# A change to a kernel

A Trainium2 kernel in raw Bass. Each change is traced through the code before it is run; then its result is given, and at the end why.

## The inputs

From the reference program:

~~~python
D_MODEL = 2048
BATCH = 1
SEQ = 256
DEPTH = 1
DEC_BATCH = 8
DEC_SEQ = 1
PAST_LEN = 2048
PAGE_SIZE = 128
N_META = 16
S5_WIDTH = D_MODEL // 2
S5_GROUP_CH = 16
S5_GROUPS = S5_WIDTH // S5_GROUP_CH
S5_STATE = 64
HG_WIDTH = D_MODEL - S5_WIDTH
HG_HEAD_DIM = 128
HG_HEADS = HG_WIDTH // HG_HEAD_DIM
HG_CHUNK = 64
IN_WIDTH = S5_WIDTH + 4 * HG_WIDTH
N_EXPERT_GROUPS = 4
EXPERTS_PER_GROUP = 8
N_EXPERTS = N_EXPERT_GROUPS * EXPERTS_PER_GROUP
EXPERT_TOP_K = 2
EXPERT_HIDDEN = D_MODEL // 4
EPS = 1e-6
kernel_name = "hymba_s5_hgrn2_hmoe_step"
~~~

The reference program's inputs, by name, type and shape:

~~~text
x_prompt: float32 [1, 256, 2048]
x_sample: float32 [8, 1, 2048]
state_s5_re: float32 [1, 8, 64, 64]
state_s5_im: float32 [1, 8, 64, 64]
state_hgrn: float32 [1, 8, 8, 128, 128]
meta_tokens: float32 [16, 2048]
norm_mix: float32 [1, 2048]
w_in: float32 [1, 2048, 5120]
s5_A_re: float32 [1, 64, 64]
s5_A_im: float32 [1, 64, 64]
s5_log_step: float32 [1, 64]
s5_B_re: float32 [1, 64, 64, 16]
s5_B_im: float32 [1, 64, 64, 16]
s5_C_re: float32 [1, 64, 16, 64]
s5_C_im: float32 [1, 64, 16, 64]
s5_D: float32 [1, 1024]
s5_w_glu: float32 [1, 1024, 1024]
s5_b_glu: float32 [1, 1024]
s5_out_gain: float32 [1, 1024]
hg_lb_logits: float32 [2, 1024]
hg_out_gain: float32 [1, 1024]
w_out: float32 [1, 2048, 2048]
norm_ffn: float32 [1, 2048]
w_coarse: float32 [1, 2048, 4]
b_coarse: float32 [1, 4]
w_fine: float32 [1, 2048, 32]
b_fine: float32 [1, 32]
w_gate: float32 [1, 32, 2048, 512]
w_up: float32 [1, 32, 2048, 512]
w_down: float32 [1, 32, 512, 2048]
norm_final: float32 [2048]
~~~

## The kernel

This version passes the check below. Parts that the changes do not touch are left out, as marked.

~~~python
import math
from contextlib import ExitStack
import concourse.bass as bass
from concourse import mybir
F32 = mybir.dt.float32
I32 = mybir.dt.int32
U32 = mybir.dt.uint32
U8 = mybir.dt.uint8
ALU = mybir.AluOpType
ACT = mybir.ActivationFunctionType
AX = mybir.AxisListType
P = 128
# ... lines 13 to 19 left out
class Chain:
    def __init__(self, eng, sem):
        self.eng, self.sem, self.n = eng, sem, 0
    def add(self, ins):
        ins.then_inc(self.sem, 1)
        self.n += 1
    def settle(self):
        self.eng.wait_ge(self.sem, self.n)
    def link(self, ins):
        self.add(ins)
        self.settle()
def hymba_step(nc, t):
    SEQ, D = t["x_prompt"].shape[1:]
    NS = t["x_sample"].shape[0]
    NM = t["meta_tokens"].shape[0]
    TP = NM + SEQ
    T = TP + NS
    TT = [P, P, T - 2 * P]
    KD = D // P
    G5, P5, C5 = t["s5_B_re"].shape[1:]
    W5 = G5 * C5
    N5 = W5 // P
    NJ = G5 * P5 // P
    HG = t["hg_out_gain"].shape[1]
    NH = HG // P
    NE, _, FH = t["w_gate"].shape[1:]
    NG = t["w_coarse"].shape[2]
    EG = NE // NG
    KF = FH // P
    CB = 256
    CAP = 64
# ... lines 51 to 54 left out
    with ctx:
# ... lines 56 to 59 left out
        SLOT = KD * CB
        ring = sb("ring", [P, 6, SLOT])
        AR_N = 5 * N5 * T + KD * T + 2 * 33 * NJ + 8536
        arena = sb("arena", [P, AR_N])
        ident = sb("ident", [P, P])
        ones = sb("ones", [P, P])
# ... lines 66 to 71 left out
        lb, one_minus_lb, lb_tmp = sb("lb", [P, NH]), sb("one_minus_lb", [P, NH]), sb("lb_tmp", [P, 3, NH])
        parity = sb("parity", [P, 3])
        fs, ks, qs = (sb(n, [P, NH, NS]) for n in ("f_samples", "k_samples", "q_samples"))
        chunk_decay = [sb(f"chunk_decay{i}", [P, 2]) for i in range(2)]
        class Carver:
            def __init__(self, base, at):
                self.base, self.at = base, at
            def __call__(self, *shape):
                n = math.prod(shape)
                v = self.base[:, self.at:self.at + n]
                self.at += n
                if len(shape) > 1:
                    names = "abcd"[:len(shape)]
                    v = v.rearrange(f"p ({' '.join(names)}) -> p {' '.join(names)}",
                                    **{n_: s for n_, s in zip(names, shape)})
                return v
        upair = ring[:, 4:6, :].rearrange("p a n -> p (a n)")
        c = Carver(arena, 0)
        uT, gT = c(N5, T), c(NH, T)
        gT_at, x1_at = N5 * T, c.at
        qT, GT, kT = c(NH, T), c(NH, T), c(NH, T)
        xnT_at = c.at
        xnT = c(KD, T)
        tab_at = c.at
        turn_table = c(2, NJ, 33)
        rest_at = c.at
# ... lines 98 to 107 left out
        assert c.at == rest_at + 7168
        Zs, fin = c(2, NS, NJ), c(2, 1 + NS, NJ)
        rms5 = c(T)
        assert c.at <= AR_N
        LV = [64, 32, 16, 8, 4, 2, 1]
        LW = [TP if b <= 8 else 2 * P for b in LV]
        LO = [sum(LW[:i]) for i in range(len(LV))]
        c = Carver(arena, rest_at)
        QK = [c(sum(LW)), c(sum(LW))]
# ... lines 117 to 126 stand in the diff
        xraw = Carver(arena, x1_at)(3, D)
        c = Carver(upair, 0)
# ... lines 129 to 135 stand in the diff
        z_tmp = [c(NS, NJ), c(NS, NJ)]
        assert c.at <= 2 * SLOT
        c = Carver(arena, tab_at)
        iI, iJ, iX, iota_i = (c(P).bitcast(I32) for _ in range(4))
        mX, mG, mL = c(P), c(P), c(P)
        c = Carver(arena, x1_at)
        x1, wr = c(3, D), c(KD, NG + NE)
        assert c.at <= xnT_at
        xn2T = Carver(arena, xnT_at)(KD, T)
# ... lines 145 to 148 left out
        _, xg0, xg1 = c(D), c(D), c(D)
# ... lines 150 to 178 left out
        PB = [ctx.enter_context(nc.psum_tensor(f"bank{i}", [P, 512], F32)) for i in range(8)]
        xn_dram = nc.dram_tensor("xn_rows", [T, D], F32, kind="Internal").ap()
        y_dram = nc.dram_tensor("expert_rows", [2 * T, D], F32, kind="Internal").ap()
        V_MIX, V_FFN, V_D, V_BGLU, V_G5, V_LB0, V_LB1, V_GH = 0, KD, 32, 40, 48, 56, 64, 72
        def sems(names):
            return [sem(n) for n in names.split()]
        x_loaded, vec_loaded, s5_loaded, wr_loaded = sems("x_loaded vec_loaded s5_loaded wr_loaded")
        slot_loaded = [sem(f"slot_loaded{i}") for i in range(6)]
        pool_consts, dve_consts, act_step, dve_step, pool_step = sems("pool_consts dve_consts act_step dve_step pool_step")
        x_rms, xn_made, xt_done, xt_copied, vec_t, vec_copied = sems("x_rms xn_made xt_done xt_copied vec_t vec_copied")
        lb_in, lb_exp = sems("lb_in lb_exp")
# ... lines 190 to 196 stand in the diff
        diff_ready, exp_ready, qk_ready, att_done, att_read = sems("diff_ready exp_ready qk_ready att_done att_read")
        kgt_done, kgt_copied, st_done, st_ready, o_done, o_copied = sems("kgt_done kgt_copied st_done st_ready o_done o_copied")
        S0_loaded = [sem(f"S0_loaded{i}") for i in range(3)]
        S0_stored = [sem(f"S0_stored{i}") for i in range(3)]
        st_stored = [sem(f"st_stored{i}") for i in range(2)]
        S0_decayed, vb_done, S1_ready, os_done, samp_copied = sems("S0_decayed vb_done S1_ready os_done samp_copied")
        glu_done, glu_read, y5g_ready, sq_ready, ss_done, rt_ready, yT_ready = sems(
            "glu_done glu_read y5g_ready sq_ready ss_done rt_ready yT_ready")
        fin_t, fin_read, fin_stored = sems("fin_t fin_read fin_stored")
        x_again, out_done, x1_ready = sems("x_again out_done x1_ready")
        r_rms, r_rstd, xn2_ready, xn2_stored, xt2_done, xt2_copied = sems(
            "r_rms r_rstd xn2_ready xn2_stored xt2_done xt2_copied")
        logit_done, sm_in, sm_exp, route_ready, rank_done, lists_ready = sems(
            "logit_done sm_in sm_exp route_ready rank_done lists_ready")
        oh_ready, list_done, idx_ready, tr_done, xgT_ready, wait_carried = sems(
            "oh_ready list_done idx_ready tr_done xgT_ready wait_carried")
        gathered, scattered = ([sem(f"{n}{i}") for i in range(2)] for n in ("gathered", "scattered"))
        gate_up_done, act_ready, h_made, hT_done, hT_ready, down_done, rows_ready, rows_free = sems(
            "gate_up_done act_ready h_made hT_done hT_ready down_done rows_ready rows_free")
        moe_done, gfin_loaded, ysum_done, f_rms, out_ready, out_stored = sems(
            "moe_done gfin_loaded ysum_done f_rms out_ready out_stored")
# ... lines 218 to 231 stand in the diff
                return [(0, meta), (NM, prompt[0:P - NM])]
            if tile == 1:
                return [(0, prompt[P - NM:2 * P - NM])]
            return [(0, prompt[2 * P - NM:SEQ]), (LAST, sample)]
        def slot(s, k):
            return ring[:, s, :].rearrange("p (k n) -> p k n", k=k)
# ... lines 238 to 248 left out
        def _(sp):
            def load_gate_up(e, q):
                w = t["w_gate"] if q % 2 == 0 else t["w_up"]
                half = D // 2
                src = w[0][bass.ds(e, 1), (q // 2) * half:(q // 2 + 1) * half, :]
                sp.dma_start(slot(MOE_SLOT[q], KD // 2), src.rearrange("a (k p) n -> p (a k) n", p=P)) \
                    .then_inc(slot_loaded[MOE_SLOT[q]], 16)
            def load_down(e, s):
                half = FH // 2
                src = t["w_down"][0][bass.ds(e, 1), (s - 4) * half:(s - 3) * half, :]
                sp.dma_start(slot(s, KF // 2), src.rearrange("a (k p) n -> p (a k) n", p=P)) \
# ... lines 260 to 279 stand in the diff
            for tile in range(3):
                for at, rows in token_rows(tile):
                    sp.dma_start(xraw[at:at + rows.shape[0], tile, :], rows).then_inc(x_loaded, 16)
            for n in range(NW + PRE_SLOTS):
                pre_load(n)
            def load_S0(b):
                if b >= 3:
# ... lines 287 to 293 stand in the diff
            for b in range(NS):
                sp.wait_ge(S1_ready, b + 1)
                sp.dma_start(t["hgrn_sample"][0, b].rearrange("h k v -> k h v"), S0[b % 3]).then_inc(S0_stored[b % 3], 16)
                sp.wait_ge(st_ready, 3 * (b + 1))
# ... lines 298 to 311 stand in the diff
                sp.wait_ge(out_done, 2 * (NO - 3 + q))
                load_gate_up(0, q)
            def round_loads(R):
                with sp.Fori(1 if is_first(R) else 0, NE) as e:
                    x = e + R * NE
                    for q in range(4):
                        sp.wait_ge(gate_up_done, x * 2 + (q // 2 - 1))
                        load_gate_up(e, q)
                    for s in (4, 5):
                        sp.wait_ge(down_done, x * 2 + (s - 5))
                        load_down(e, s)
            run_rounds(sp, round_loads)
            sp.wait_ge(moe_done, 1)
            sp.dma_start(gfin, t["norm_final"].rearrange("(a n) -> a n", a=1).broadcast_to([P, D])).then_inc(gfin_loaded, 16)
            for tile in range(3):
                if tile == 2:
                    sp.wait_ge(ysum_done, 1)
# ... lines 329 to 333 left out
            for tile in range(3):
                sp.wait_ge(out_ready, tile + 1)
                if tile == 0:
                    sp.dma_start(y[0:P - NM, :], x1[NM:P, 0, :]).then_inc(out_stored, 16)
                elif tile == 1:
                    sp.dma_start(y[P - NM:2 * P - NM, :], x1[:, 1, :]).then_inc(out_stored, 16)
                else:
                    sp.dma_start(y[2 * P - NM:SEQ, :], x1[0:LAST, 2, :]).then_inc(out_stored, 16)
                    sp.dma_start(t["y_sample"][:, 0, :], x1[LAST:LAST + NS, 2, :]).then_inc(out_stored, 16)
            sp.wait_ge(out_stored, 64)
            for b in range(3):
                sp.wait_ge(S0_stored[b], 16 * len(range(b, NS, 3)))
            for b in range(2):
                sp.wait_ge(st_stored[b], 16 * NH // 2)
        @block.scalar
        def _(act):
            for name, at in (("norm_mix", V_MIX), ("norm_ffn", V_FFN), ("s5_D", V_D), ("s5_b_glu", V_BGLU),
                             ("s5_out_gain", V_G5), ("hg_lb_logits", V_LB0), ("hg_out_gain", V_GH)):
                rows = t[name].rearrange("a (k p) -> (a k) p", p=P)
                act.dma_start(vrow[at:at + rows.shape[0], :], rows).then_inc(vec_loaded, 16)
            act.dma_start(r5[0:NJ, 0, :], t["s5_A_re"].rearrange("a (j g) p -> (a j) (g p)", g=2)).then_inc(s5_loaded, 16)
            act.dma_start(r5[0:NJ, 1, :], t["s5_A_im"].rearrange("a (j g) p -> (a j) (g p)", g=2)).then_inc(s5_loaded, 16)
            act.dma_start(r5[0:NJ, 2, 0:2], t["s5_log_step"].rearrange("a (j g) -> (a j) g", g=2)).then_inc(s5_loaded, 16)
            for z, name in enumerate(("state_s5_re", "state_s5_im")):
                src = t[name][0].rearrange("(h b) (j g) p -> h b j (g p)", g=2, h=2)
                for half in range(2):
                    act.dma_start(h0row[:, z, half, :], src[half].rearrange("b j n -> (b j) n")).then_inc(s5_loaded, 16)
# ... lines 361 to 363 left out
            act.dma_start(bias36[:, 0:NG], t["b_coarse"].broadcast_to([P, NG])).then_inc(wr_loaded, 16)
            act.dma_start(bias36[:, NG:NG + NE], t["b_fine"].broadcast_to([P, NE])).then_inc(wr_loaded, 16)
            step = Chain(act, act_step)
            def token_rms(src, scratch, signal):
# ... lines 368 to 371 left out
                for tile in range(3):
                    n = TT[tile]
                    s = token_stats[0:n, tile:tile + 1]
                    nc.scalar.activation(s, s, ACT.Sqrt, bias=eps_col[0:n, :], scale=1.0 / D).then_inc(signal, 1)
# ... lines 376 to 379 left out
            nc.scalar.activation(r5[0:NJ, 2, 2:4], r5[0:NJ, 2, 0:2], ACT.Exp).then_inc(s5_exp, 1)
            act.wait_ge(s5_exp_in, 1)
            nc.scalar.activation(r5[0:NJ, 3, :], r5[0:NJ, 10, :], ACT.Exp).then_inc(s5_exp, 1)
            act.wait_ge(lb_in, 1)
            nc.scalar.activation(lb_tmp[:, 0:2, :], lb_tmp[:, 0:2, :], ACT.Exp).then_inc(lb_exp, 1)
            act.wait_ge(s5_sin_in, 1)
            nc.scalar.activation(r5[0:NJ, 6, :], r5[0:NJ, 4, :], ACT.Sin).then_inc(s5_sin, 1)
            nc.scalar.activation(r5[0:NJ, 7, :], r5[0:NJ, 5, :], ACT.Sin).then_inc(s5_sin, 1)
# ... lines 388 to 413 stand in the diff
            for n in range(NW):
                if STEPS[n] == ("f", 0):
# ... lines 416 to 431 stand in the diff
                nc.scalar.activation(QK[b], QK[b], ACT.Exp)
                if h >= 2:
                    act.wait_ge(o_done, h - 1)
                    act.wait_ge(st_ready, 3 * (h - 1))
                nc.scalar.activation(qG[b], GT[:, h, 0:TP], ACT.Exp)
                nc.scalar.activation(chunk_decay[b][:, :], GT[:, h, 2 * P - 1:TP:LAST], ACT.Exp)
                for c0, n in CHUNKS:
# ... lines 439 to 452 stand in the diff
            act.wait_ge(o_copied, NH)
            nc.scalar.activation(qT, kT, ACT.Square).then_inc(sq_ready, 1)
            act.wait_ge(ss_done, 1)
            nc.scalar.activation(rms5, PB[3][:, 0:T], ACT.Sqrt, bias=eps_col[:, :], scale=1.0 / W5).then_inc(rt_ready, 1)
            for h in range(NH):
                act.wait_ge(ss_done, h + 2)
                nc.scalar.activation(GT[:, h, :], PB[4 + h % 2][:, 0:T], ACT.Sqrt, bias=eps_col[:, :],
                                     scale=1.0 / P).then_inc(rt_ready, 1)
            for z in range(2):
                act.wait_ge(fin_t, z + 1)
                nc.scalar.activation(fin_rows[0:3 * NJ, z, :, :], PB[z][0:3 * NJ, 0:3 * P].rearrange("p (a n) -> p a n", a=3),
                                     ACT.Copy).then_inc(fin_read, 1)
            act.wait_ge(fin_read, 2)
            for z, (pn, sn) in enumerate((("s5_re_prompt", "s5_re_sample"), ("s5_im_prompt", "s5_im_sample"))):
                act.dma_start(t[pn][0, 0].rearrange("(j g) p -> j (g p)", g=2), fin_rows[0:NJ, z, 0, :]).then_inc(fin_stored, 16)
                rows = t[sn][0].rearrange("b (j g) p -> (b j) (g p)", g=2)
                act.dma_start(rows[0:2 * NJ], fin_rows[NJ:3 * NJ, z, 0, :]).then_inc(fin_stored, 16)
                act.dma_start(rows[2 * NJ:5 * NJ], fin_rows[0:3 * NJ, z, 1, :]).then_inc(fin_stored, 16)
# ... lines 471 to 476 stand in the diff
                n = TT[tile]
                nc.scalar.activation(xn_rows[0:n, tile, :], x1[0:n, tile, :], ACT.Copy,
                                     scale=token_stats[0:n, 3 + tile:4 + tile]).then_inc(xn2_ready, 1)
                act.wait_ge(xn2_ready, tile + 1)
# ... lines 481 to 485 left out
            nc.scalar.activation(chunk_decay[0][:, :], chunk_decay[0][:, :], ACT.Copy).then_inc(rows_ready, 1)
            def round_act(R):
                with act.Fori(0, NE // 2) as i:
                    for b in range(2):
# ... lines 490 to 493 left out
                        nc.scalar.activation(up[0:CAP, :], PB[b][CAP:P, :], ACT.Copy).then_inc(act_ready, 1)
# ... lines 495 to 501 left out
            for tile in range(3):
# ... lines 503 to 506 left out
                nc.scalar.activation(s, s, ACT.Sqrt, bias=eps_col[0:n, :], scale=1.0 / D).then_inc(f_rms, 1)
        @block.gpsimd
        def _(pool):
# ... lines 510 to 544 left out
            pool.wait_ge(y5_ready, N5)
            for h in range(NH):
                b = h % 2
                pool.wait_ge(G_ready, h + 1)
# ... lines 549 to 592 left out
        def _(pe):
# ... lines 594 to 596 left out
            def transpose_tokens(src, ready, done, copied):
                for tile in range(3):
                    n = TT[tile]
                    pe.wait_ge(ready, tile + 1)
                    for q in range(KD // 4):
                        unit = tile * (KD // 4) + q
                        if unit >= 4:
                            pe.wait_ge(copied, unit - 3)
                        for a in range(4):
                            k = 4 * q + a
                            ins = pe.transpose(PB[unit % 4][:, a * P:a * P + n], src[0:n, tile, k * P:(k + 1) * P],
# ... lines 608 to 614 stand in the diff
                pe.wait_ge(slot_loaded[s], 16 * (n // PRE_SLOTS + 1))
                if n == 0:
                    pe.wait_ge(xt_copied, 12)
                for b in range(2):
                    unit = 2 * n + b
# ... lines 620 to 637 stand in the diff
                if j % 4 == 0:
                    pe.wait_ge(proj_read, i + 1)
                if j >= 1:
                    pe.wait_ge(bu_read, j)
                else:
                    pe.wait_ge(mat_copied, 8)
                for z in range(2):
                    ins = pe.matmul(PB[4 + z][:, 0:T], BT[z][rows, i, :], uT[rows, i, :], start=True, stop=True)
                ins.then_inc(bu_done, 1)
            def y_of(j):
                i, a = j // 4, j % 4
                pe.wait_ge(h_ready, j + 1)
                if a == 0 and i >= 1:
                    pe.wait_ge(y5_ready, i)
# ... lines 652 to 655 left out
            def parameters(n):
                if n == 0:
# ... lines 658 to 662 left out
                    for z in range(2):
                        for half in range(2):
                            at = z * 2 * P + half * P
                            ins = pe.transpose(PB[6][:, at:at + P], h0row[:, z, half, :], ident[:, :])
                    ins.then_inc(par_t, 1)
                else:
                    pe.wait_ge(mat_ready, n)
                    pe.wait_ge(par_copied, 2)
                    for z in range(2):
                        for q in range(2):
                            bank = PB[4 + 2 * z + q]
                            if n == 2:
                                pe.wait_ge(mat_copied, 2 * z + q + 1)
                            for a in range(4):
                                i = 4 * q + a
                                src = BP[z][:, i, :] if n == 1 else CP[z][:, i].rearrange("p a b -> p (a b)")
# ... lines 679 to 697 stand in the diff
                if h >= 1:
                    pe.wait_ge(S1_ready, h)
                for z in range(2):
# ... lines 701 to 711 stand in the diff
                    ins = pe.matmul(PB[2][:, 0:T], slot(s, N5)[:, k, (h % 4) * P:(h % 4 + 1) * P], uT[:, k, :],
                                    start=(k == 0), stop=(k == N5 - 1))
                ins.then_inc(glu_done, 1)
                pe.wait_ge(qk_ready, h + 1)
                if h >= 1:
                    pe.wait_ge(kgt_copied, h)
                for q, (c0, n_) in enumerate(CHUNKS):
                    ins = pe.transpose(PB[7][0:n_, q * P:(q + 1) * P], kG[b][:, c0:c0 + n_], ident[:, :])
                ins.then_inc(kgt_done, 1)
                for l in range(8):
# ... lines 722 to 724 left out
                    bank = PB[4 + l % 2]
                    for c0, n_ in (CHUNKS if l >= 3 else CHUNKS[:2]):
                        if l < 7:
                            k_ = q_ = QK[b][:, LO[l] + c0:LO[l] + c0 + n_]
                        else:
# ... lines 730 to 735 stand in the diff
                for q, (c0, n_) in enumerate(CHUNKS):
                    ins = pe.matmul(PB[3][:, q * P:(q + 1) * P], kGt[b][0:n_, q, :], v_tok[0:n_, q, cols], start=True, stop=True)
                ins.then_inc(st_done, 1)
                pe.wait_ge(att_read, 8 * (h + 1))
# ... lines 740 to 742 left out
                for q, (c0, n_) in enumerate(CHUNKS):
# ... lines 744 to 749 left out
                for hd in range(NH):
                    at = 3 * P + hd * NS + h
                    ins = pe.matmul(PB[7][:, at:at + 1], S0[h % 3][:, hd, :], qs[:, hd, h:h + 1], start=True, stop=True)
                ins.then_inc(os_done, 1)
            for z in range(2):
                flat = fin[:, z].rearrange("p a b -> p (a b)")
                for a in range(3):
                    ins = pe.transpose(PB[z][0:3 * NJ, a * P:(a + 1) * P], flat[:, a * 3 * NJ:(a + 1) * 3 * NJ], ident[:, :])
                ins.then_inc(fin_t, 1)
            pe.wait_ge(sq_ready, 1)
            for i in range(N5):
                ins = pe.matmul(PB[3][:, 0:T], ones[:, :], sgT[:, i, :], start=(i == 0), stop=(i == N5 - 1))
            ins.then_inc(ss_done, 1)
            pe.wait_ge(sq_ready, 2)
            for h in range(NH):
                if h >= 2:
# ... lines 766 to 786 stand in the diff
            pe.wait_ge(xt2_copied, 12)
            pe.wait_ge(wr_loaded, 64)
            for tile in range(3):
                for k in range(KD):
                    at = tile * (NG + NE)
                    ins = pe.matmul(PB[6][0:TT[tile], at:at + NG + NE], xn2T[:, k, tile * P:tile * P + TT[tile]], wr[:, k, :],
                                    start=(k == 0), stop=(k == KD - 1))
            ins.then_inc(logit_done, 1)
            pe.wait_ge(route_ready, 1)
            for q in range(4):
                for tile in range(min(q + 1, 3)):
                    last = tile == min(q, 2)
# ... lines 799 to 815 left out
            def round_pe(R):
# ... lines 817 to 824 left out
                with pe.Fori(0, NE // 2) as i:
                    for b in range(2):
# ... lines 827 to 831 left out
                        for half in range(2):
                            sg_, su_ = MOE_SLOT[2 * half], MOE_SLOT[2 * half + 1]
                            pe.wait_ge(slot_loaded[sg_], x * 16 + 16 * (FILLS[sg_] + 1))
                            pe.wait_ge(slot_loaded[su_], x * 16 + 16 * (FILLS[su_] + 1))
# ... lines 836 to 852 left out
                        for half in range(2):
                            pe.wait_ge(slot_loaded[4 + half], x * 16 + 16)
                            for k in range(KF // 2):
                                f = half * (KF // 2) + k
                                for cc in range(4):
                                    at = (cc % 2) * CAP
# ... lines 859 to 864 left out
        def _(dve):
            step = Chain(dve, dve_step)
            TS, TTo, STT = nc.vector.tensor_scalar, nc.vector.tensor_tensor, nc.vector.scalar_tensor_tensor
# ... lines 868 to 881 left out
            def copy_transposed(dst, gain, done, copied):
                for tile in range(3):
                    n = TT[tile]
                    for q in range(KD // 4):
                        unit = tile * (KD // 4) + q
# ... lines 887 to 974 left out
            TS(ang_sin, ang_sin, 0.5, -0.5, ALU.min, ALU.max).then_inc(ang_ready, 1)
# ... lines 976 to 978 left out
            TS(ang_cos, ang_cos, 0.5, -0.5, ALU.min, ALU.max).then_inc(ang_ready, 1)
            fr, fi = (sc5[:, q, :].unsqueeze(2).broadcast_to([P, NJ, C5]) for q in (4, 5))
            for z in range(2):
# ... lines 982 to 992 left out
                step.settle()
            nc.vector.tensor_copy(parity[:, 2:3], parity[:, 1:2]).then_inc(mat_ready, 1)
            dve.wait_ge(table_ready, 2)
            for n in range(2):
                for z in range(2):
                    for q in range(2):
# ... lines 999 to 1004 stand in the diff
                cos, sin = turn[b][:, 0], turn[b][:, 1]
                dve.wait_ge(bu_done, j + 1)
                dve.wait_ge(turn_ready, j + 1)
                if j >= 2:
                    dve.wait_ge(h_used, j - 1)
                    dve.wait_ge(fin_copied, j - 1)
                if j >= 1:
                    dve.wait_ge(h_ready, j)
                step.add(TTo(M1[:, 0], re[:, 0:TP], cos, ALU.mult))
# ... lines 1014 to 1017 left out
                TTo(Hst[b][:, 1, TP:T], im[:, TP:T], Zs[:, 1, :, j], ALU.add).then_inc(bu_read, 1)
# ... lines 1019 to 1029 left out
                step.settle()
                TTo(Hst[b][:, 0, 0:TP], M1[:, 0], M2[:, 0], ALU.subtract).then_inc(turn_used, 1)
                TTo(Hst[b][:, 1, 0:TP], M1[:, 1], M2[:, 1], ALU.add).then_inc(h_ready, 1)
                if j % 4 == 3:
                    i = j // 4
# ... lines 1035 to 1060 stand in the diff
                for l, B in enumerate(LV):
                    o = QK[b][:, LO[l]:LO[l] + LW[l]].rearrange("p (n two b) -> p n two b", two=2, b=B)
                    for side, src in ((0, kT), (1, qT)):
                        s = src[:, h, 0:LW[l]].rearrange("p (n two b) -> p n two b", two=2, b=B)
                        TTo(o[:, :, side, :], o[:, :, side, :], s[:, :, side, :], ALU.mult)
                TTo(qG[b], qG[b], qT[:, h, 0:TP], ALU.mult)
                TTo(kG[b], kG[b], kT[:, h, 0:TP], ALU.mult).then_inc(qk_ready, 1)
# ... lines 1068 to 1075 left out
                TTo(S0[h % 3], S0[h % 3], vk, ALU.add).then_inc(S1_ready, 1)
                for l in range(8):
# ... lines 1078 to 1081 left out
                    bank = PB[4 + l % 2]
# ... lines 1083 to 1092 left out
                for q in range(3):
                    part = PB[3][:, q * P:(q + 1) * P]
# ... lines 1095 to 1100 left out
            dve.wait_ge(glu_read, NH)
            TTo(uT, uT, sgT, ALU.mult).then_inc(y5g_ready, 1)
            dve.wait_ge(os_done, NS)
# ... lines 1104 to 1107 left out
            for i in range(N5):
                ins = STT(uT[:, i, :], uT[:, i, :], vecs[:, V_G5 + i:V_G5 + i + 1], rms5, ALU.mult, ALU.mult)
            ins.then_inc(yT_ready, 1)
            dve.wait_ge(rt_ready, 1 + NH)
            step.link(nc.vector.reciprocal(GT, GT))
# ... lines 1113 to 1118 stand in the diff
                for b in range(2):
                    unit = 2 * o + b
                    dve.wait_ge(out_done, unit + 1)
                    cols = slice(o * CB, (o + 1) * CB)
# ... lines 1123 to 1135 stand in the diff
            dve.wait_ge(wr_loaded, 64)
            dve.wait_ge(logit_done, 1)
            step.settle()
            NL = NG + NE
            step.add(TTo(lg[:, 0:2, :], PB[6][:, 0:2 * NL].rearrange("p (a n) -> p a n", a=2),
                         bias36.unsqueeze(1).broadcast_to([P, 2, NL]), ALU.add))
            step.link(TTo(lg[0:TT[2], 2, :], PB[6][0:TT[2], 2 * NL:3 * NL], bias36[0:TT[2], :], ALU.add))
# ... lines 1143 to 1148 left out
            TTo(e8, lg[:, :, 0:NG], gmax[:, :, 0:1].broadcast_to([P, 3, NG]), ALU.subtract).then_inc(sm_in, 1)
# ... lines 1150 to 1285 left out
~~~

## The check

Each version is built for the chip and then run in the instruction-level simulator with its race detector on. The run must end, and the outputs must be finite and agree with the reference within bounds. A version can fail by a data race, a semaphore race, a deadlock, NaN or inf, wrong values, a read of memory that it has not written, or a refusal by the build. The simulator fills memory that was never written with NaN and refuses most reads of bytes that still belong to an earlier tile.

## Change 1, to the kernel above

~~~diff
--- before.py
+++ after.py
@@ -117,10 +117,10 @@
         att, qG, kG = ([c(TP), c(TP)] for _ in range(3))
         kGt, Sst = ([c(3, P), c(3, P)] for _ in range(2))
         assert c.at <= rest_at + 7168
-        c = Carver(arena, xnT_at)
-        S0 = [c(NH, P) for _ in range(3)]
-        vk = c(NH, P)
-        fin_rows = Carver(arena, tab_at)(2, 3, P)
+        c = Carver(arena, tab_at)
+        S0_last, vk = c(NH, P), c(NH, P)
+        assert c.at <= rest_at
+        fin_rows = Carver(arena, xnT_at)(2, 3, P)
         c = Carver(arena, gT_at)
         vrow, h0row, r5 = c(P), c(2, 2, P), c(12, P)
         assert c.at <= x1_at
@@ -129,7 +129,12 @@
         v_tok = c(3, HG)
         mat_at = c.at
         BT, CT = [c(N5, P), c(N5, P)], [c(N5, P), c(N5, P)]
-        sgT = Carver(upair, mat_at)(N5, T)
+        v_part = c(4, CB)
+        assert c.at <= 2 * SLOT
+        c = Carver(upair, mat_at)
+        sgT = c(N5, T)
+        S0 = [c(NH, P), c(NH, P), S0_last]
+        assert c.at <= 2 * SLOT
         c = Carver(upair, 0)
         xsq = c(D)
         ang_r, ang_n, ang_cos, ang_sin = (c(NJ, 33) for _ in range(4))
@@ -190,7 +195,8 @@
         s5_exp_in, s5_exp, s5_sin_in, s5_sin, s5r_ready = sems("s5_exp_in s5_exp s5_sin_in s5_sin s5r_ready")
         par_t, par_copied, ang_ready, table_ready = sems("par_t par_copied ang_ready table_ready")
         mat_ready, mat_t, mat_copied = sems("mat_ready mat_t mat_copied")
-        proj_done, proj_read = sems("proj_done proj_read")
+        proj_done, proj_read, v_summed, g_done, g_read, silu_done = sems(
+            "proj_done proj_read v_summed g_done g_read silu_done")
         bu_done, bu_read, turn_ready, turn_used = sems("bu_done bu_read turn_ready turn_used")
         h_ready, h_used, y_done, y5_ready, fin_copied = sems("h_ready h_used y_done y5_ready fin_copied")
         gelu_done, k_ready, lnf_done, G_ready = sems("gelu_done k_ready lnf_done G_ready")
@@ -218,14 +224,28 @@
         yrow_loaded = [sem(f"yrow_loaded{i}") for i in range(2)]
         PART_AT = {"u": 0, "q": W5, "f": W5 + HG, "v": W5 + 2 * HG, "g": W5 + 3 * HG}
         NB = W5 // CB
-        STEPS = [(part, m) for part in "ufqvg" for m in range(NB)]
-        NW, NGLU, NO = len(STEPS), 2, D // CB
-        NPRE = NW + NGLU + NO
+        STEPS = [(part, m) for part in "ufqv" for m in range(NB)]
+        NW, NO = len(STEPS), D // CB
         PRE_SLOTS = 4
+        HEAD_BLOCKS = [("g", 0, 2), ("glu", 0, 4), ("g", 1, 4), ("g", 2, 6), ("glu", 1, 8), ("g", 3, 8)]
+        G_BLOCK = [NW + i for i, blk in enumerate(HEAD_BLOCKS) if blk[0] == "g"]
+        GLU_BLOCK = [NW + i for i, blk in enumerate(HEAD_BLOCKS) if blk[0] == "glu"]
+        OUT_AT = NW + len(HEAD_BLOCKS)
+        NPRE = OUT_AT + NO
         FILLS = [len(range(s, NPRE, PRE_SLOTS)) for s in range(4)] + [0, 0]
         MOE_SLOT = (2, 3, 0, 1)
-        S5_TILES = {n: [2 * (n - NB), 2 * (n - NB) + 1] for n in range(NB, NW)}
+        QUARTERS = 4
+        S5_TILES = {}
+        for j in range(NJ):
+            at = QUARTERS * NB + j * QUARTERS * (NW - NB) // NJ
+            S5_TILES[divmod(at, QUARTERS)] = j
+        STEP_OF = {j: n for (n, _), j in S5_TILES.items()}
+        assert len(S5_TILES) == NJ
         CHUNKS = ((0, P), (P, P), (2 * P, LAST))
+        F_TILE = min(j for j in range(NJ) if STEPS[STEP_OF[j]][0] == "q") + 1
+        LN_STEP = STEP_OF[F_TILE + NH - 1] + 1
+        G_TILE = NJ - NH
+        assert STEP_OF[G_TILE] > LN_STEP
         def token_rows(tile):
             meta, prompt, sample = t["meta_tokens"], t["x_prompt"][0], t["x_sample"][:, 0]
             if tile == 0:
@@ -260,20 +280,22 @@
                     .then_inc(slot_loaded[s], 16)
             def pre_load(n):
                 last = n - PRE_SLOTS
-                if last >= NW + NGLU:
-                    sp.wait_ge(out_done, 2 * (last - NW - NGLU + 1))
+                if last >= OUT_AT:
+                    sp.wait_ge(out_done, 2 * (last - OUT_AT + 1))
                 elif last >= NW:
-                    sp.wait_ge(glu_done, N5 // 2 * (last - NW + 1))
+                    kind, _, used = HEAD_BLOCKS[last - NW]
+                    sp.wait_ge(g_done if kind == "g" else glu_done, used)
                 elif last >= 0:
                     sp.wait_ge(proj_done, 2 * (last + 1))
-                if n < NW:
-                    part, m = STEPS[n]
-                    c0 = PART_AT[part] + m * CB
-                    src = t["w_in"][0, :, c0:c0 + CB]
-                elif n < NW + NGLU:
-                    src = t["s5_w_glu"][0, :, (n - NW) * 2 * CB:(n - NW + 1) * 2 * CB]
+                if n < OUT_AT:
+                    part, m = STEPS[n] if n < NW else HEAD_BLOCKS[n - NW][:2]
+                    if part == "glu":
+                        src = t["s5_w_glu"][0, :, m * 2 * CB:(m + 1) * 2 * CB]
+                    else:
+                        c0 = PART_AT[part] + m * CB
+                        src = t["w_in"][0, :, c0:c0 + CB]
                 else:
-                    o = n - NW - NGLU
+                    o = n - OUT_AT
                     src = t["w_out"][0, :, o * CB:(o + 1) * CB]
                 sp.dma_start(slot(n % PRE_SLOTS, src.shape[0] // P), src.rearrange("(k p) n -> p k n", p=P)) \
                     .then_inc(slot_loaded[n % PRE_SLOTS], 16)
@@ -287,7 +309,7 @@
                     sp.wait_ge(os_done, b - 2)
                     sp.wait_ge(S0_stored[b % 3], 16 * (b // 3))
                 else:
-                    sp.wait_ge(proj_done, 2 * NW)
+                    sp.wait_ge(y5_ready, N5)
                 sp.dma_start(S0[b % 3], t["state_hgrn"][0, b].rearrange("h k v -> k h v")).then_inc(S0_loaded[b % 3], 16)
             for b in range(3):
                 load_S0(b)
@@ -298,14 +320,18 @@
                 sp.dma_start(t["hgrn_prompt"][0, 0, b], Sst[b % 2][:, 2, :]).then_inc(st_stored[b % 2], 16)
                 if b + 3 < NS:
                     load_S0(b + 3)
+                for n in {0: (20,), 2: (22,), 3: (21,), 4: (23,)}.get(b, ()):
+                    pre_load(n)
             sp.wait_ge(yT_ready, 2)
             for tile in range(3):
                 for at, rows in token_rows(tile):
                     sp.dma_start(x1[at:at + rows.shape[0], tile, :], rows).then_inc(x_again, 16)
             sp.dma_start(wr[:, :, 0:NG], t["w_coarse"][0].rearrange("(k p) n -> p k n", p=P)).then_inc(wr_loaded, 16)
             sp.dma_start(wr[:, :, NG:NG + NE], t["w_fine"][0].rearrange("(k p) n -> p k n", p=P)).then_inc(wr_loaded, 16)
-            for n in range(NW + PRE_SLOTS, NPRE):
+            for n in range(OUT_AT + 2, NPRE):
                 pre_load(n)
+            for b in range(2):
+                sp.wait_ge(S0_stored[b], 16 * len(range(b, NS, 3)))
             for s in (4, 5):
                 load_down(0, s)
             for q in range(4):
@@ -388,26 +414,26 @@
             for z, ang in ((1, ang_sin), (0, ang_cos)):
                 act.wait_ge(ang_ready, 2 - z)
                 nc.scalar.activation(turn_table[:, z], ang, ACT.Sin, scale=6.283185).then_inc(table_ready, 1)
-            def evac(n):
+            def evac(n, b):
                 part, m = STEPS[n]
-                for b in range(2):
-                    unit = 2 * n + b
-                    act.wait_ge(proj_done, unit + 1)
-                    bank, i = PB[unit % 4], 2 * m + b
-                    if part == "u":
-                        ins = nc.scalar.activation(uT[:, i, :], bank[:, 0:T], ACT.Copy)
-                    elif part == "f":
-                        ins = nc.scalar.activation(GT[:, i, :], bank[:, 0:T], ACT.Sigmoid)
-                    elif part == "q":
-                        ins = nc.scalar.activation(qT[:, i, :], bank[:, 0:T], ACT.Copy, scale=float(P) ** -0.5)
-                    elif part == "g":
-                        ins = nc.scalar.activation(gT[:, i, :], bank[:, 0:T], ACT.Silu)
-                    elif b == 0:
-                        ins = nc.scalar.activation(v_tok[:, 0:2, m * CB:(m + 1) * CB],
-                                                   bank[:, 0:2 * CB].rearrange("p (a n) -> p a n", a=2), ACT.Copy)
-                    else:
-                        ins = nc.scalar.activation(v_tok[0:TT[2], 2, m * CB:(m + 1) * CB], bank[0:TT[2], 0:CB], ACT.Copy)
-                    ins.then_inc(proj_read, 1)
+                unit = 2 * n + b
+                act.wait_ge(proj_done, unit + 1)
+                bank, i = PB[unit % 4], 2 * m + b
+                if part == "u":
+                    ins = nc.scalar.activation(uT[:, i, :], bank[:, 0:T], ACT.Copy)
+                elif part == "f":
+                    ins = nc.scalar.activation(GT[:, i, :], bank[:, 0:T], ACT.Sigmoid)
+                elif part == "q":
+                    ins = nc.scalar.activation(qT[:, i, :], bank[:, 0:T], ACT.Copy, scale=float(P) ** -0.5)
+                elif b == 0:
+                    ins = nc.scalar.activation(v_tok[:, 0:2, m * CB:(m + 1) * CB],
+                                               bank[:, 0:2 * CB].rearrange("p (a n) -> p a n", a=2), ACT.Copy)
+                else:
+                    if m:
+                        act.wait_ge(v_summed, m)
+                    for a in range(4):
+                        ins = nc.scalar.activation(v_part[0:TT[2], a, :], bank[32 * a:32 * a + TT[2], 0:CB], ACT.Copy)
+                ins.then_inc(proj_read, 1)
             def keep_last(j):
                 act.wait_ge(h_ready, j + 1)
                 nc.scalar.activation(fin[:, :, :, j], Hst[j % 2][:, :, TP - 1:T], ACT.Copy).then_inc(fin_copied, 1)
@@ -416,16 +442,21 @@
                     act.wait_ge(xt_done, 12)
                 if STEPS[n] == ("v", 0):
                     act.wait_ge(mat_copied, 8)
-                evac(n)
-                for j in S5_TILES.get(n, []):
-                    if j >= 1:
-                        keep_last(j - 1)
+                for b in range(2):
+                    evac(n, b)
+                    for q in (2 * b, 2 * b + 1):
+                        if S5_TILES.get((n, q), 0) >= 1:
+                            keep_last(S5_TILES[n, q] - 1)
+                if n == LN_STEP:
+                    act.wait_ge(k_ready, NH)
+                    nc.scalar.activation(GT, GT, ACT.Ln).then_inc(lnf_done, 1)
             keep_last(NJ - 1)
             act.wait_ge(y5_ready, N5)
             nc.scalar.activation(uT, uT, ACT.Gelu_apprx_tanh).then_inc(gelu_done, 1)
-            act.wait_ge(k_ready, NH)
-            nc.scalar.activation(GT, GT, ACT.Ln).then_inc(lnf_done, 1)
-            for h in range(NH):
+            def keep_g(i):
+                act.wait_ge(g_done, i + 1)
+                nc.scalar.activation(gT[:, i, :], PB[2][:, 0:T], ACT.Copy).then_inc(g_read, 1)
+            def exponents(h):
                 b = h % 2
                 act.wait_ge(G_ready, h + 1)
                 act.wait_ge(diff_ready, h + 1)
@@ -439,14 +470,23 @@
                     ins = nc.scalar.activation(kG[b][:, c0:c0 + n], GT[:, h, c0:c0 + n], ACT.Exp,
                                                bias=GT[:, h, c0 + n - 1:c0 + n], scale=-1.0)
                 ins.then_inc(exp_ready, 1)
+            keep_g(0)
+            exponents(0)
+            for h in range(NH):
+                b = h % 2
                 act.wait_ge(kgt_done, h + 1)
                 nc.scalar.activation(kGt[b][:, 0:2, :], PB[7][:, 0:2 * P].rearrange("p (a n) -> p a n", a=2), ACT.Copy)
                 nc.scalar.activation(kGt[b][0:LAST, 2, :], PB[7][0:LAST, 2 * P:3 * P], ACT.Copy).then_inc(kgt_copied, 1)
                 act.wait_ge(glu_done, h + 1)
                 nc.scalar.activation(sgT[:, h, :], PB[2][:, 0:T], ACT.Sigmoid,
                                      bias=vecs[:, V_BGLU + h:V_BGLU + h + 1]).then_inc(glu_read, 1)
+                if h + 1 < NH:
+                    exponents(h + 1)
+                    keep_g(h + 1)
                 act.wait_ge(o_done, h + 1)
                 nc.scalar.activation(kT[:, h, 0:TP], PB[6][:, 0:TP], ACT.Copy).then_inc(o_copied, 1)
+            act.wait_ge(g_read, NH)
+            nc.scalar.activation(gT, gT, ACT.Silu).then_inc(silu_done, 1)
             act.wait_ge(y5g_ready, 1)
             nc.scalar.activation(sgT, uT, ACT.Square).then_inc(sq_ready, 1)
             act.wait_ge(samp_copied, 1)
@@ -471,6 +511,7 @@
                 act.dma_start(rows[5 * NJ:8 * NJ], fin_rows[0:3 * NJ, z, 2, :]).then_inc(fin_stored, 16)
             act.wait_ge(fin_stored, 16 * 8)
             act.wait_ge(x1_ready, 2 * NO)
+            act.wait_ge(S0_stored[2], 16 * len(range(2, NS, 3)))
             token_rms(x1, yout[0], r_rms)
             act.wait_ge(r_rstd, 1)
             for tile in range(3):
@@ -608,7 +649,13 @@
                                                ident[0:n, 0:n])
                         ins.then_inc(done, 1)
             transpose_tokens(xraw, xn_made, xt_done, xt_copied)
-            def project(n, half_work):
+            def last_tile(bank, lhs, w):
+                for k in range(KD):
+                    at = 32 * (k % 4)
+                    ins = pe.matmul(bank[at:at + TT[2], 0:CB], lhs[k][:, 2 * P:T], w[:, k, :], start=(k < 4), stop=(k >= KD - 4),
+                                    tile_position=(0, at))
+                return ins
+            def project(n, quarter_work):
                 part, _ = STEPS[n]
                 s = n % PRE_SLOTS
                 w = slot(s, KD)
@@ -620,18 +667,24 @@
                     if unit >= 4:
                         pe.wait_ge(proj_read, unit - 3)
                     bank = PB[unit % 4]
-                    if part == "v":
-                        for tile in ((0, 1) if b == 0 else (2,)):
-                            at = (tile % 2) * CB
+                    if part == "v" and b == 0:
+                        for tile in range(2):
                             for k in range(KD):
-                                ins = pe.matmul(bank[0:TT[tile], at:at + CB], xnT[:, k, tile * P:tile * P + TT[tile]],
+                                ins = pe.matmul(bank[:, tile * CB:(tile + 1) * CB], xnT[:, k, tile * P:(tile + 1) * P],
                                                 w[:, k, :], start=(k == 0), stop=(k == KD - 1))
+                            if tile == 0:
+                                quarter_work(0)
+                    elif part == "v":
+                        quarter_work(2)
+                        ins = last_tile(bank, [xnT[:, k] for k in range(KD)], w)
                     else:
                         for k in range(KD):
                             ins = pe.matmul(bank[:, 0:T], w[:, k, b * P:(b + 1) * P], xnT[:, k, :],
                                             start=(k == 0), stop=(k == KD - 1))
+                            if k == KD // 2 - 1:
+                                quarter_work(2 * b)
                     ins.then_inc(proj_done, 1)
-                    half_work(b)
+                    quarter_work(2 * b + 1)
             def bu(j):
                 i, a = j // 4, j % 4
                 rows = slice(32 * a, 32 * a + 32)
@@ -679,19 +732,32 @@
                                 ins = pe.transpose(bank[:, a * P:(a + 1) * P], src, ident[:, :])
                             ins.then_inc(mat_t, 1)
             for n in range(NW):
-                tiles = S5_TILES.get(n)
-                def between(b):
-                    if tiles:
-                        j = tiles[b]
+                def between(q):
+                    if (n, q) in S5_TILES:
+                        j = S5_TILES[n, q]
                         bu(j)
                         if j >= 1:
                             y_of(j - 1)
-                    elif b == 1 and 1 <= n <= 3:
+                    elif q == QUARTERS - 1 and 1 <= n <= 3:
                         parameters(n - 1)
                 project(n, between)
             y_of(NJ - 1)
+            def project_g(i, ks):
+                n = G_BLOCK[i // 2]
+                s = n % PRE_SLOTS
+                if ks[0] == 0:
+                    pe.wait_ge(slot_loaded[s], 16 * (n // PRE_SLOTS + 1))
+                    if i >= 1:
+                        pe.wait_ge(glu_read, i)
+                for k in ks:
+                    ins = pe.matmul(PB[2][:, 0:T], slot(s, KD)[:, k, (i % 2) * P:(i % 2 + 1) * P], xnT[:, k, :],
+                                    start=(k == 0), stop=(k == KD - 1))
+                if ks[-1] == KD - 1:
+                    ins.then_inc(g_done, 1)
+            pe.wait_ge(proj_read, 2 * NW)
+            project_g(0, range(KD))
             pe.wait_ge(y5_ready, N5)
-            pe.wait_ge(proj_read, 2 * NW)
+            pe.wait_ge(v_summed, NB)
             for h in range(NH):
                 b = h % 2
                 cols = slice(h * P, (h + 1) * P)
@@ -701,11 +767,9 @@
                     ins = pe.matmul(PB[z][:, :], ident[0:TT[2], LAST + h:LAST + h + 1].broadcast_to([TT[2], P]),
                                     v_tok[0:TT[2], 2, z * 512:(z + 1) * 512], start=True, stop=True)
                 ins.then_inc(vb_done, 1)
-                if h == 0:
-                    pe.wait_ge(gelu_done, 1)
-                else:
-                    pe.wait_ge(glu_read, h)
-                n = NW + h // 4
+                pe.wait_ge(gelu_done, 1)
+                pe.wait_ge(g_read, h + 1)
+                n = GLU_BLOCK[h // 4]
                 s = n % PRE_SLOTS
                 pe.wait_ge(slot_loaded[s], 16 * (n // PRE_SLOTS + 1))
                 for k in range(N5):
@@ -730,6 +794,8 @@
                             k_, q_ = kT[:, h, c0:c0 + n_], qT[:, h, c0:c0 + n_]
                         ins = pe.matmul(bank[0:n_, c0:c0 + n_], k_, q_, start=True, stop=True)
                     ins.then_inc(att_done, 1)
+                    if h + 1 < NH:
+                        project_g(h + 1, (2 * l, 2 * l + 1))
                 pe.wait_ge(kgt_copied, h + 1)
                 if h >= 1:
                     pe.wait_ge(st_ready, 3 * h)
@@ -766,21 +832,26 @@
                     pe.wait_ge(rt_ready, h)
                 pe.matmul(PB[4 + h % 2][:, 0:T], ones[:, :], qT[:, h, :], start=True, stop=True).then_inc(ss_done, 1)
             yT = [uT[:, k] for k in range(N5)] + [gT[:, k] for k in range(NH)]
-            pe.wait_ge(yT_ready, 2)
+            pe.wait_ge(yT_ready, 1)
             pe.wait_ge(fin_read, 2)
             for o in range(NO):
-                n = NW + NGLU + o
+                n = OUT_AT + o
                 s = n % PRE_SLOTS
                 pe.wait_ge(slot_loaded[s], 16 * (n // PRE_SLOTS + 1))
                 for b in range(2):
                     unit = 2 * o + b
                     if unit >= 4:
                         pe.wait_ge(x1_ready, unit - 3)
-                    for tile in ((0, 1) if b == 0 else (2,)):
-                        at = (tile % 2) * CB
-                        for k in range(KD):
-                            ins = pe.matmul(PB[unit % 4][0:TT[tile], at:at + CB], yT[k][:, tile * P:tile * P + TT[tile]],
-                                            slot(s, KD)[:, k, :], start=(k == 0), stop=(k == KD - 1))
+                    if b == 0:
+                        for half in range(2):
+                            if o == 0 and half:
+                                pe.wait_ge(yT_ready, 2)
+                            for tile in range(2):
+                                for k in range(half * N5, half * N5 + N5):
+                                    ins = pe.matmul(PB[unit % 4][:, tile * CB:(tile + 1) * CB], yT[k][:, tile * P:(tile + 1) * P],
+                                                    slot(s, KD)[:, k, :], start=(k == 0), stop=(k == KD - 1))
+                    else:
+                        ins = last_tile(PB[unit % 4], yT, slot(s, KD))
                     ins.then_inc(out_done, 1)
             pe.wait_ge(x1_ready, 2 * NO)
             transpose_tokens(xn_rows, xn2_ready, xt2_done, xt2_copied)
@@ -999,6 +1070,23 @@
                         dve.wait_ge(mat_t, 4 * n + 2 * z + q + 1)
                         nc.vector.tensor_copy((BT, CT)[n][z][:, 4 * q:4 * q + 4, :],
                                               PB[4 + 2 * z + q][:, :].rearrange("p (a n) -> p a n", a=4)).then_inc(mat_copied, 1)
+            def make_k(h):
+                dve.wait_ge(proj_read, 4 * NB)
+                step.link(TS(GT[:, h, :], GT[:, h, :], one_minus_lb[:, h:h + 1], lb[:, h:h + 1], ALU.mult, ALU.add))
+                step.add(nc.vector.tensor_copy(fs[:, h, :], GT[:, h, TP:T]))
+                TS(kT[:, h, :], GT[:, h, :], -1.0, 1.0, ALU.mult, ALU.add).then_inc(k_ready, 1)
+            def sum_ln_f(h):
+                dve.wait_ge(lnf_done, 1)
+                for c0, n in CHUNKS:
+                    ins = nc.vector.tensor_tensor_scan(GT[:, h, c0:c0 + n], ones[:, 0:1].broadcast_to([P, n]),
+                                                       GT[:, h, c0:c0 + n], 0.0, ALU.mult, ALU.add)
+                ins.then_inc(G_ready, 1)
+            def add_v_parts(n):
+                m = STEPS[n][1]
+                dve.wait_ge(proj_read, 2 * n + 2)
+                v = v_part[0:TT[2]]
+                step.link(TTo(v[:, 0:2, :], v[:, 0:2, :], v[:, 2:4, :], ALU.add))
+                TTo(v_tok[0:TT[2], 2, m * CB:(m + 1) * CB], v[:, 0, :], v[:, 1, :], ALU.add).then_inc(v_summed, 1)
             for j in range(NJ):
                 b = j % 2
                 re, im = PB[4], PB[5]
@@ -1035,26 +1123,20 @@
                     dve.wait_ge(h_used, j + 1)
                     STT(uT[:, i, :], uT[:, i, :], vecs[:, V_D + i:V_D + i + 1], PB[6][:, 0:T], ALU.mult, ALU.add) \
                         .then_inc(y5_ready, 1)
-            dve.wait_ge(proj_read, 2 * NW)
-            for h in range(NH):
-                step.add(TS(GT[:, h, :], GT[:, h, :], one_minus_lb[:, h:h + 1], lb[:, h:h + 1], ALU.mult, ALU.add))
-            step.settle()
-            step.add(nc.vector.tensor_copy(fs[:, :, :], GT[:, :, TP:T]))
-            for h in range(NH):
-                TS(kT[:, h, :], GT[:, h, :], -1.0, 1.0, ALU.mult, ALU.add).then_inc(k_ready, 1)
-            dve.wait_ge(k_ready, NH)
+                if F_TILE <= j < F_TILE + NH:
+                    make_k(j - F_TILE)
+                if j >= G_TILE:
+                    sum_ln_f(j - G_TILE)
+                n = STEP_OF[j] - 1
+                if STEPS[n][0] == "v" and STEP_OF[j - 1] == n:
+                    add_v_parts(n)
+            add_v_parts(NW - 1)
             step.add(nc.vector.tensor_copy(ks[:, :, :], kT[:, :, TP:T]))
             step.add(nc.vector.tensor_copy(qs[:, :, :], qT[:, :, TP:T]))
             dve.wait_ge(fin_copied, NJ)
             for b in range(2):
                 step.add(nc.vector.memset(att[b], 0.0))
             step.settle()
-            dve.wait_ge(lnf_done, 1)
-            for h in range(NH):
-                for c0, n in CHUNKS:
-                    ins = nc.vector.tensor_tensor_scan(GT[:, h, c0:c0 + n], ones[:, 0:1].broadcast_to([P, n]),
-                                                       GT[:, h, c0:c0 + n], 0.0, ALU.mult, ALU.add)
-                ins.then_inc(G_ready, 1)
             for h in range(NH):
                 b = h % 2
                 dve.wait_ge(exp_ready, h + 1)
@@ -1113,6 +1195,7 @@
             for h in range(NH):
                 step.add(STT(kT[:, h, :], kT[:, h, :], vecs[:, V_GH + h:V_GH + h + 1], GT[:, h, :], ALU.mult, ALU.mult))
             step.settle()
+            dve.wait_ge(silu_done, 1)
             TTo(gT, gT, kT, ALU.mult).then_inc(yT_ready, 1)
             dve.wait_ge(x_again, 16 * 5)
             for o in range(NO):
@@ -1123,13 +1206,14 @@
                     if b == 0:
                         x_, p_ = x1[:, 0:2, cols], PB[unit % 4][:, 0:2 * CB].rearrange("p (a n) -> p a n", a=2)
                     else:
-                        x_, p_ = x1[0:TT[2], 2, cols], PB[unit % 4][0:TT[2], 0:CB]
+                        x_ = x1[0:TT[2], 2, cols]
+                        for a in range(3):
+                            step.link(TTo(x_, x_, PB[unit % 4][32 * a:32 * a + TT[2], 0:CB], ALU.add))
+                        p_ = PB[unit % 4][96:96 + TT[2], 0:CB]
                     TTo(x_, x_, p_, ALU.add).then_inc(x1_ready, 1)
             dve.wait_ge(r_rms, 3)
             step.add(nc.vector.reciprocal(token_stats[:, 3:5], token_stats[:, 0:2]))
             nc.vector.reciprocal(token_stats[0:TT[2], 5:6], token_stats[0:TT[2], 2:3]).then_inc(r_rstd, 1)
-            for b in range(3):
-                dve.wait_ge(S0_stored[b], 16 * len(range(b, NS, 3)))
             copy_transposed(xn2T, V_FFN, xt2_done, xt2_copied)
             step.add(nc.vector.memset(lg, 0.0))
             step.add(nc.vector.memset(c8, LOWEST))
~~~

### Trace

1. Hunks in order.
- Carvers: `S0_last, vk` at `tab_at`; `fin_rows` moves to `xnT_at`.
- `upair`: new `v_part = c(4, CB)` after `BT, CT`; `sgT` and `S0[0..1]` carved from `mat_at`.
- Semaphores: `v_summed g_done g_read silu_done` added.
- Schedule: `STEPS` loses "g"; `HEAD_BLOCKS`, `OUT_AT`, quarter-step `S5_TILES`, `F_TILE`, `LN_STEP`, `G_TILE`.
- SP: `pre_load` waits and sources; `load_S0` waits `y5_ready` instead of `proj_done`; blocks 20 to 23 loaded in the head loop; final loads start at 24; `S0_stored` waits move in.
- ACT: `evac(n, b)` fills `v_part`; `Ln` moved into the steps; `keep_g`, `exponents`, late `Silu`; `S0_stored[2]` wait.
- PE: `last_tile` (banks 0 to 3, four quadrants), quarter work, `project_g` on `PB[2]`, split output projection.
- DVE: `make_k`, `sum_ln_f`, `add_v_parts`; four-part sum into `x1`; `silu_done` wait; old waits removed.

2. Sizes. T = 16 + 256 + 8 = 280, TP = 272, TT[2] = 24, LAST = 16, KD = 16, N5 = NH = 8, NJ = 32, NB = 4. NW = 16, OUT_AT = 22, NPRE = 30. SLOT = 16·256 = 4096 elements, so `upair` holds 8192. At `tab_at`, 2·1024 = 2048 elements fit in the table's 2·32·33 = 2112.

3. Slots. Blocks 16 to 21 go to slots 0, 1, 2, 3, 0, 1. SP loads block 20 after `g_done` 2 (head 0 projects g 1), 22 after `g_done` 4 (head 2 projects g 3), 21 after `glu_done` 4 (head 3), 23 after `g_done` 6 (head 4 projects g 5). Block 20 is first used at head 4, and block 21 by `project_g(6, ...)` in head 5; both loads come earlier in SP order. Block 24 waits `glu_done` 8, 25 waits `g_done` 8, 26 waits `out_done` 2. Block 22 expects 16·6 on slot 2, whose fills are 2, 6, 10, 14, 18, 22. The counts agree.

4. S5 tiles. `at = 16 + 48j//32`: j = 0 gives (4,0), j = 11 gives (8,0), j = 19 gives (11,0), j = 24 gives (13,0), j = 27 gives (14,0), j = 30 gives (15,1), j = 31 gives (15,2). So F_TILE = 12, LN_STEP = 12, G_TILE = 24, and step 13 > 12 satisfies the assert.

5. Can ACT's `k_ready` wait after step 12 close a cycle? DVE's `make_k(7)` follows tile 19. Tile 19 needs `keep_last(17)`, already issued, and `y_of(19)`, which PE does at (11,2). `make_k` needs `proj_read` 16, reached in step 7. `sum_ln_f(0)` at tile 24 waits `lnf_done`, which needs nothing later than tile 19. No cycle.

6. Can `v_summed` close one? ACT's `evac(13, 1)` waits `v_summed` 1, made after tile 24 by `add_v_parts(12)`, which waits `proj_read` 26. Tile 24 needs `bu(24)` at (13,0) and `keep_last(22)` from step 12. Step 14 needs the sum after tile 27, whose `y_of(27)` comes with `bu(28)` at (14,2), before `last_tile`. Step 15 needs the sum after tile 30, which needs `keep_last(28)`, done in step 14. Each supplier lies ahead.

7. The removed `dve.wait_ge(k_ready, NH)`: does the `ks` copy read `kT` unsettled? DVE has by then passed `lnf_done`, which ACT raises after `act.wait_ge(k_ready, NH)`. That orders it.

8. `last_tile` opens four groups in one bank, at partitions 0, 32, 64 and 96, each with `start=(k < 4)`. Do the starts clear each other? The Trainium skill's PSUM page says the clear covers only the quadrants written, and groups in different quadrants are independent. k = 0..3 start, 12..15 stop, one of each per quadrant. The readers take 24 partitions of each quadrant, all written. DVE's sum has one SBUF and one PSUM tensor input, with `step.link` between the read-modify-writes of `x1`.

9. `PB[2]` alternates: `project_g(i)` waits `glu_read` i, GLU waits `g_read` h + 1. `project_g(0)` waits `proj_read` 32. ACT runs `exponents(h+1)` before `keep_g(h+1)`, and its needs (`o_done` h, `st_ready` 3h) belong to earlier heads. No conflict in the printed lines.

10. The `upair` carving in elements. `v_tok` is 0 to 3072, so `mat_at` = 3072. `BT, CT` take 4·8·128 = 4096, to 7168. `v_part` takes 4·256 = 1024: 7168 to 8192, exactly full. The second carver starts at 3072: `sgT` is 8·280 = 2240, to 5312; `S0[0]` to 6336; `S0[1]` 6336 to 7360. So `S0[1]` shares 7168 to 7360 with `v_part`, the first 192 columns of part a = 0, on partitions 0 to 23. Is the last use of `v_part` ordered before the load of `S0[1]`?

11. The load: `sp.wait_ge(y5_ready, N5)`, then `sp.dma_start(S0[b % 3], ...)` for b = 0, 1, 2. The eighth `y5_ready` comes from the STT at j = 31, under `j % 4 == 3`. After that STT, DVE still runs `sum_ln_f(7)` and, after the loop, `add_v_parts(NW - 1)`. That last call does `TTo(v[:, 0:2, :], v[:, 0:2, :], v[:, 2:4, :], ALU.add)` and then reads `v[:, 0, :]`. The signal SP waits for therefore precedes the last reads and write of `v_part` in DVE's own order.

12. Could another SP wait cover it? Before `load_S0(0)`, SP ran `pre_load(19)`, which waits `proj_done` 2·16 = 32. That is PE's signal, raised before ACT evacuates. SP waits on no `v_summed` and no `proj_read` in the printed lines. `S1_ready` is waited only after all three initial loads are issued.

13. ACT's write is open as well. `evac(15, 1)` writes `v_part` after `proj_done` 32. Tile 31 on DVE needs `fin_copied` 30, that is `keep_last(29)`, issued at (15,1) before `evac(15, 1)`. `y_of(31)` needs `h_ready` 32 but no `proj_read` 32. So the eighth `y5_ready` does not imply that the last `v_part` write is done.

14. The other overlaps under the same wait close. `S0[0]` and the rest of `S0[1]` lie over `CT`, last read by `y_of(31)`, which precedes the eighth `y5_ready`. `S0_last` and `vk` lie over `turn_table`; the DVE tiles wait `turn_ready`, and tile 31 is past it. `fin_rows` lies over `xnT`, last read by `project_g(7)`, ahead of the `fin_t` transposes on PE. Later, `load_down` into slots 4 and 5 waits `S0_stored[0]` and `S0_stored[1]`, and ACT waits `S0_stored[2]` before the code that follows.

15. Weighing. The slot counts, tile schedule, quadrant groups and `PB[2]` hand-offs hold. The fault is the DMA of `S0[1]` into 192 columns that `add_v_parts(15)` still reads and writes, and that `evac(15, 1)` may still be writing. Nothing printed orders the two sides, on any schedule, so a happens-before detector should report it whatever the timing. Wrong last-tile v values or a wrong state for sample 1 would only be consequences. The forecast is a data race in SBUF, between the `S0[1]` load and the last `v_part` accesses.

Verdict before the run: it fails with a data race (chance of passing: 4 in 100).

### Result

The version failed with a data race.

~~~text
RaceCondition: Single-core race (core 0)
WRITE(ring) without proper synchronization with prior op WRITE(ring) which is Activation instruction #105, but this WRITE is only synchronized with Activation instructions through #104. The current op is SDMA packets on HWDGE queue of SP (qSPDynamicHW) engines 0,1,2,3,4,5,6,7,8,9,10,11,12,13,14,15 (#26 on engine 0).
Prior Instruction I-482 : ACT Activation wait:S[v_summed]>=3 out=[dt.float32@ring_set+23552:[[24576, 24], [1, 256]]] in=[dt.float32@bank3_set:[[512, 24], [1, 256]], 0, 1, 0] func=ActivationFunctionType.Copy 
Current Instruction I-96 :  SP DMACopy wait:S[y5_ready]>=8 out=[dt.float32@ring_set+22720:[[24576, 128], [128, 8], [1, 128]]] in=[dt.float32@in_state_hgrn_dram_set+131072:[[128, 128], [16384, 8], [1, 128]]] queue=qSPDynamicHW mode=Copy oob_is_err=True cce_op=AluOpType.bypass single_packet=False ant_dge_precooked=True  update:S[S0_loaded1]+=16
~~~

## Trying a fix

Steps 10 to 13 found it: I-482 is `evac(15, 1)` at ring 23552, `v_part`; I-96 loads `S0[1]` from 22720 after only `y5_ready` 8. The load needs `v_summed` 4. Step 8 missed tile 1's `start` clearing tile 0's open group in the output projection; its loops are reordered.

~~~diff
--- before.py
+++ after.py
@@ -311,4 +311,5 @@
                 else:
                     sp.wait_ge(y5_ready, N5)
+                    sp.wait_ge(v_summed, NB)
                 sp.dma_start(S0[b % 3], t["state_hgrn"][0, b].rearrange("h k v -> k h v")).then_inc(S0_loaded[b % 3], 16)
             for b in range(3):
@@ -844,8 +845,8 @@
                         pe.wait_ge(x1_ready, unit - 3)
                     if b == 0:
-                        for half in range(2):
-                            if o == 0 and half:
-                                pe.wait_ge(yT_ready, 2)
-                            for tile in range(2):
+                        for tile in range(2):
+                            for half in range(2):
+                                if o == 0 and half:
+                                    pe.wait_ge(yT_ready, 2)
                                 for k in range(half * N5, half * N5 + N5):
                                     ins = pe.matmul(PB[unit % 4][:, tile * CB:(tile + 1) * CB], yT[k][:, tile * P:(tile + 1) * P],
~~~

`v_summed` 4 follows `proj_read` 32 and both DVE sums, so it covers the ACT writes and the DVE accesses; none of them needs `S0`, so no cycle arises. With tile outside half, each 16-matmul group closes before the next `start` in that bank, and tile 0 still begins on `yT_ready` 1. The wait for 2 needs only DVE and ACT work. The main risk is another fault in the left-out lines or later overlaps. Chance of passing: 80 in 100.

The patched version failed with a data race.

~~~text
RaceCondition: Single-core race (core 0)
WRITE(arena) without proper synchronization with prior op READ(arena) which is Activation instruction #109, but this WRITE is only synchronized with Activation instructions through #108.
Prior Instruction I-490 : ACT Activation wait:S[h_ready]>=31 out=[dt.float32@arena_set+25502:[[26328, 128], [32, 18]]] in=[dt.float32@arena_set+22415:[[26328, 128], [280, 2], [1, 9]], 0, 1, 0] func=ActivationFunctionType.Copy  update:S[fin_copied]++1
Current Instruction I-502 : ACT Activation out=[dt.float32@arena_set+22592:[[26328, 128], [1, 128]]] in=[dt.float32@arena_set+6720:[[26328, 128], [1, 128]], dt.float32@arena_set+6847:[[26328, 128], [1, 1]], -1, 0] func=ActivationFunctionType.Exp 
~~~

### A second try, on top of the first

The `v_part` race is gone and a second one that it hid shows; the loop reorder has not been reached. I-490 is `keep_last(30)`, reading `Hst[0]`: 22415 is 22144 plus TP-1, and its second run ends at 22704. I-502 is the first `kG[0]` write in `exponents(0)`, 22592 to 22720. Both run on ACT, whose program order alone does not order them. `y5_ready` 8 follows tile 31, which waited only for `fin_copied` 30, so `keep_last(30)` and `keep_last(31)` stay open. Before the change, `G_ready` came after DVE's `fin_copied` NJ wait; moving the scans to tiles 24 to 31 lost that cover. ACT must wait for its own `fin_copied` NJ before `exponents(0)`, which also covers `Hst[1]` under `kG` and `kGt`.

~~~diff
--- before.py
+++ after.py
@@ -473,4 +473,5 @@
                 ins.then_inc(exp_ready, 1)
             keep_g(0)
+            act.wait_ge(fin_copied, NJ)
             exponents(0)
             for h in range(NH):
~~~

All 32 `fin_copied` increments come from `keep_last` calls that ACT has already issued, so the wait cannot deadlock, and it covers both late reads before any `qG`, `kG` or `kGt` write. DVE's `att` memsets keep their own wait. PE's final transposes still follow `qk_ready`, which follows DVE's wait. The risk left is another ordering that moved `G_ready` used to supply to left-out Pool lines, or a fault in the output projection. Chance of passing: 80 in 100.

The patched version passed the check.

The last run passes: with the three hunks together, the check finds no race and no wrong value. The waits on `v_summed` and `fin_copied` cure both reported races. The loop reorder was tested by no run alone, and it gives up the start of tile 1's first eight matmuls before `yT_ready` 2. "needs only DVE and ACT work" is false: ACT also waits for PE's `ss_done`, issued earlier. `Hst[1]`'s place was guessed. The patched version was not run on a chip.

## Why change 1 failed

The rule that decides both races is the messages' own: a write must be synchronized with another engine's prior access to its bytes, and on ScalarE with that engine's own prior access too. Before the change there was no `v_part`, and `S0` lay over `xnT`, loaded after `proj_done` reached `2 * NW`.

The second race is a lost transitive order. `exponents` never waited for ACT's late `Hst` reads by name; the order came through DVE, whose scans stood below its own `fin_copied` wait. Once a signal is raised earlier, any order that it no longer carries and that a consumer still needs has to be supplied again.

A chip is exposed too: the code lets state and v partial sums overwrite each other, and the Trainium skill's overview calls unsynced concurrent access to the same memory a real hazard. That holds for the first race. The second lies between two ScalarE instructions with others between them, and the Trainium skill's page on TensorE calls ScalarE's queue strict FIFO. No run shows what a chip would do there, so the `fin_copied` wait may do no more than meet the check's rule.

The trace in hindsight. The forecast was right. Steps 10, 11 and 13 decided it; step 13 found the very pair reported. Step 5 is false where it says `lnf_done` "needs nothing later than tile 19": ACT issues `Ln` after `keep_last(22)`, which waits `h_ready` 23; that still precedes tile 24, so no cycle follows. Step 14's `turn_table` closing rests on left-out readers. Step 1 is false where it gives `last_tile` banks 0 to 3: it is called only for b = 1, so `unit` is odd and the banks are 1 and 3.

The trace missed the second race, which the first one hid until it was mended. Step 7 asked only what the removed `k_ready` wait meant for `kT`, and step 9 listed `o_done` and `st_ready` as what `exponents` needs, leaving out its `G_ready` and `diff_ready` waits. Neither asked which order `G_ready` had carried from `fin_copied`.

It also missed a likely fault in the output projection. In `for half in range(2)`, tile 1's start follows tile 0's first eight matmuls in the same bank and quadrants. The Trainium skill's PSUM page says such a start clears the bits, so tile 0's second half overwrites its partial sum. Step 8 tested only `last_tile`. The patched version reorders these loops, but no run had the old order with both races mended, so that fault is not shown by a run.

To carry over. When a change places a scratch buffer under a region that a DMA or an engine later writes, check that the waits before that write imply that the scratch's last write and last read are done. A signal that the same engine raises before them does not imply it. When a change raises a signal earlier, list the waits that used to stand before it, and check that each consumer still gets the order they gave.
